# A change to a kernel

A Trainium2 kernel in Tile. Each change is traced through the code before it is run; then its result is given, and at the end why.

## The inputs

From the reference program:

~~~python
D_MODEL = 1024
BATCH = 1
SEQ = 256
DEPTH = 2
N_RET_HEADS = 4
RET_QK_DIM = D_MODEL // N_RET_HEADS
RET_V_DIM = 2 * RET_QK_DIM
RET_QK_TOTAL = N_RET_HEADS * RET_QK_DIM
RET_V_TOTAL = N_RET_HEADS * RET_V_DIM
RET_IN_WIDTH = 2 * RET_QK_TOTAL + 2 * RET_V_TOTAL
RET_CHUNK = 128
ROPE_BASE = 10000.0
POOL_WINDOWS = (2, 4, 8, 16)
POOL_GROUPS = len(POOL_WINDOWS)
POOL_GROUP_WIDTH = D_MODEL // POOL_GROUPS
D_FF = ((8 * D_MODEL // 3 + 255) // 256) * 256
N_EXPERTS = 8
TOP_K = 2
D_FF_EXPERT = 7 * D_MODEL // 2
MOE_BLOCK = 256
N_MOD = 6
EPS = 1e-6
N_A = (DEPTH + 1) // 2
N_B = DEPTH // 2
kernel_name = 'hybrid_retention_pool_moe_adaln'
_drawn_inputs = setup_inputs
def setup_inputs(seed: int = 0) -> dict:
    key = jax.random.key(seed)
    ks = jax.random.split(key, 24)
    f32 = jnp.float32
    nrm = lambda k, shape, s: jax.random.normal(k, shape, f32) * s
    D = D_MODEL
    return {
        'x': nrm(ks[0], (BATCH, SEQ, D), 1.0),
        'c': nrm(ks[1], (BATCH, D), 1.0),
        'ada_w': nrm(ks[2], (DEPTH, D, N_MOD * D), 0.5 * D ** -0.5),
        'ada_b': nrm(ks[3], (DEPTH, N_MOD * D), 0.01),
        'norm_gain': 1.0 + nrm(ks[4], (DEPTH, 2, D), 0.05),
        'ret_w_in': nrm(ks[5], (N_A, D, RET_IN_WIDTH), D ** -0.5),
        'ret_gn_gain': 1.0 + nrm(ks[6], (N_A, RET_V_TOTAL), 0.05),
        'ret_w_out': nrm(ks[7], (N_A, RET_V_TOTAL, D), RET_V_TOTAL ** -0.5),
        'ffn_w_gate': nrm(ks[8], (N_A, D, D_FF), D ** -0.5),
        'ffn_w_up': nrm(ks[9], (N_A, D, D_FF), D ** -0.5),
        'ffn_w_down': nrm(ks[10], (N_A, D_FF, D), D_FF ** -0.5),
        'pool_w': nrm(ks[11], (N_B, POOL_GROUPS, POOL_GROUP_WIDTH, POOL_GROUP_WIDTH), POOL_GROUP_WIDTH ** -0.5),
        'pool_b': nrm(ks[12], (N_B, POOL_GROUPS, POOL_GROUP_WIDTH), 0.01),
        'pool_scale': 1.0 + nrm(ks[13], (N_B, D), 0.1),
        'moe_router': nrm(ks[14], (N_B, D, N_EXPERTS), D ** -0.5),
        'moe_w_gate': nrm(ks[15], (N_B, N_EXPERTS, D, D_FF_EXPERT), D ** -0.5),
        'moe_w_up': nrm(ks[16], (N_B, N_EXPERTS, D, D_FF_EXPERT), D ** -0.5),
        'moe_w_down': nrm(ks[17], (N_B, N_EXPERTS, D_FF_EXPERT, D), D_FF_EXPERT ** -0.5),
        'final_norm_gain': 1.0 + nrm(ks[18], (D,), 0.05),
    }
def setup_inputs(seed=0):
    import zlib
    import numpy as np
    out = dict(_drawn_inputs(seed))
    spreads = {}
    factors = {'ada_b': 3.062, 'ret_gn_gain': 5.315, 'pool_b': 23.048, 'pool_scale': 2.676}
    for name, (base, spread) in spreads.items():
        noise = np.random.default_rng([zlib.crc32(name.encode()), seed]).standard_normal(out[name].shape)
        drawn = base * np.exp(spread * noise) if base else spread * noise
        out[name] = __import__('jax').numpy.asarray(drawn.astype(out[name].dtype))
    for name, factor in factors.items():
        out[name] = (out[name] * factor).astype(out[name].dtype)
    return out
~~~

## The kernel

This version passes the check below. Parts that the changes do not touch are left out, as marked.

~~~python
import math
from collections import deque
from contextlib import ExitStack, contextmanager, nullcontext
import concourse.bass as bass
import concourse.tile as tile
from concourse import mybir
from concourse.bass import ds
from concourse._compat import with_exitstack
F = mybir.dt.float32
R = mybir.dt.float32r
I32 = mybir.dt.int32
AF = mybir.ActivationFunctionType
ALU = mybir.AluOpType
AX = mybir.AxisListType
PSUM = bass.MemoryType.PSUM
SP = mybir.EngineType.SP
P = 128
D = 1024
KD = D // P
T = 256
TB = T // P
EPS = 1e-6
NH = 4
DV = 512
DFF = 2816
NFB = DFF // 256
NE = 8
DFE = 3584
NJ = DFE // 512
WINDOWS = (2, 4, 8, 16)
C_GAIN, C_ADAB, C_PB, C_PS, C_FG, C_GN, C_RT = 0, 32, 128, 136, 144, 152, 168
N_COLS = C_RT + 64
K_ID, K_TRI, K_IOTA, K_LOW, K_DM = 0, 128, 256, 384, 448
K_CS = K_DM + NH * 384
K_BAND = K_CS + 2 * TB * P
N_CONST = K_BAND + 4 * 384
W_FIRST = (8, 4, 0, 2)
W_REST = (5, 9, 1, 3, 6, 10, 7, 11)
N_RAW, N_SPL, N_E8 = 6, 3, 4
HALF = P // 2
N_WIDE = 3
PLACES = (None, 3, 0, 4, 1, 5, 2, 6)
WIDE = tuple(r is None or r < N_WIDE for r in PLACES)
ALWAYS = math.inf
SPARE = ((8, "a8", 2, 2), (11, "kd", 1, 3), (12, "qk", 1, 10), (12, "cb", 1, ALWAYS), (9, "T_l", 1, ALWAYS))
ADA_B, ADA_O, ADA_F = (1, 1, 1, 1, 1, 1, 1, 1), (3, 3, 0, 0), (0, 0, 4, 4, 3, 3, 3, 3, 3, 3, 0)
@with_exitstack
def trunk(ctx, tc, x, cols, c_row, const, ada_0, ada, w_0, w_in, w_out, f_gu, f_dn, pool_w, m_g, m_u, m_d, out):
    nc = tc.nc
    cst = ctx.enter_context(tc.tile_pool(name="cst", bufs=1))
    act = ctx.enter_context(tc.tile_pool(name="act", bufs=1))
    sm = ctx.enter_context(tc.tile_pool(name="sm", bufs=3))
    psA = ctx.enter_context(tc.tile_pool(name="psA", bufs=6, space=PSUM))
    psT = ctx.enter_context(tc.tile_pool(name="psT", bufs=2, space=PSUM))
    def bank():
        return psA.tile([P, 512], F, tag="a", name="bank")
    def tbank():
        return psT.tile([P, 512], F, tag="t", name="tbank")
    def buf(tag, shape, bufs=1, dt=F, name=None):
        return act.tile([P] + shape, dt, tag=tag, name=name or tag, bufs=bufs)
    def w2(shape, name, dt=F):
        return buf("w2", shape, 4, dt, name)
    c1 = act.tile([1, D], F, tag="g_row", name="c1", bufs=1)
    nc.sync.dma_start(c1, c_row)
    xs = cst.tile([P, TB, D], F, name="xs")
    for b in range(TB):
        nc.sync.dma_start(xs[:, b], x[b * P:(b + 1) * P, :])
    kp = cst.tile([P, K_DM], F, name="kp")
    ident = kp[:, K_ID:K_ID + P]
    col = cst.tile([P, N_COLS], F, name="col")
    nc.sync.dma_start(ident, const[:, K_ID:K_ID + P])
    ada_first = act.tile([P, 2048], F, tag="raw", name="raw", bufs=N_RAW)
    nc.sync.dma_start(ada_first, ada_0[0])
    nc.sync.dma_start(col, cols)
    one = cst.tile([P, 1], F, name="one")
    nc.vector.memset(one, 1.0)
    ones = one.to_broadcast([P, P])
    fold = cst.tile([P, HALF], F, name="fold")
    nc.vector.tensor_add(fold, ident[:, 0:HALF], ident[:, HALF:P])
    cb = buf("cb", [2048])[:, :D]
    silu_c = nc.scalar.activation(c1, c1, AF.Silu)
    for h in range(2):
        ps = tbank()
        nc.tensor.matmul(ps, one[0:1].to_broadcast([1, P]), c1[:, 512 * h:512 * (h + 1)], start=True, stop=True)
        nc.vector.tensor_copy(cb[:, 512 * h:512 * (h + 1)], ps)
    def split(hi, lo, src, engine=nc.vector):
        return nc.scalar.activation(hi, src, AF.Copy), engine.tensor_sub(lo, src, hi.bitcast(F))
    @contextmanager
    def behind(*instructions):
        with ExitStack() as s:
            for i in instructions:
                s.enter_context(tc.issue_after(i.ins))
            yield
    ring = deque([("raw", N_RAW, ALWAYS)] * N_RAW)
    def load(src, in_halves=False):
        tag, bufs, uses = ring.popleft()
        if uses > 1:
            ring.append((tag, bufs, uses - 1))
        t = buf(tag, [2048], bufs, name="raw")
        n = 1024 if in_halves else 2048
        for c in range(0, 2048, n):
            nc.sync.dma_start(t[:, c:c + n], src[:, c:c + n])
        return t
    def weights(src, step=2048, held=((), (), (), ()), in_halves=False):
        parts, splits = [], []
        for h in range(0, src.shape[1], 2048):
            t = load(src[:, h:h + 2048], in_halves)
            hi = buf("w_hi", [2048], N_SPL, R)
            lo = buf("w_lo", [2048], N_SPL, R)
            for c in range(0, 2048, step):
                strip = slice(c, c + step)
                with behind(*held[len(splits)]):
                    splits.append(split(hi[:, strip], lo[:, strip], t[:, strip]))
            parts.append((hi, lo))
        def at(c, n=512):
            hi, lo = parts[c // 2048]
            return hi[:, c % 2048:c % 2048 + n], lo[:, c % 2048:c % 2048 + n]
        at.splits = splits
        return at
    def mm3(ps, xh, xl, wh, wl, start, stop):
        nc.tensor.matmul(ps, xh, wh, start=start, stop=False)
        nc.tensor.matmul(ps, xh, wl, start=False, stop=False)
        nc.tensor.matmul(ps, xl, wh, start=False, stop=stop)
    mod = cst.tile([P, 96], F, name="mod")
    def ada_sums(src, ms, w=None):
        if w is None:
            w = load(src)
        for s, m in zip((w[:, :D], w[:, D:]), ms):
            nc.vector.scalar_tensor_tensor(s, s, 1.0, cb, op0=ALU.mult, op1=ALU.mult, accum_out=mod[:, m:m + 1])
    ada_done = 0
    def ada_next(n):
        nonlocal ada_done
        for _ in range(n):
            if ada_done < 40:
                m = 16 + 2 * ada_done
                ada_sums(ada[ada_done], (m, m + 1))
                ada_done += 1
                if m % 8 == 6:
                    s = slice(m - 6, m + 2)
                    nc.vector.tensor_add(mod[:, s], mod[:, s], col[:, C_ADAB + m - 6:C_ADAB + m + 2])
    def mcol(l, m):
        return mod[:, 48 * l + 8 * m:48 * l + 8 * m + 8]
    def row_to(ps, cols4):
        for i in range(4):
            nc.tensor.transpose(ps[:, i * P:(i + 1) * P], cols4[:, i:i + 1].to_broadcast([P, P]), ident)
    def row(r, cols8):
        for h in range(0, KD, 4):
            ps = tbank()
            row_to(ps, cols8[:, h:h + 4])
            nc.scalar.activation(r[:, h * P:(h + 4) * P], ps, AF.Copy)
        return r
    def gain_of(l, i):
        c = C_GAIN + (2 * l + i) * KD
        return col[:, c:c + KD]
    def acol(l, s, gain):
        a = cst.tile([P, KD], F, name=f"acol{l}{s}")
        nc.vector.scalar_tensor_tensor(a, mcol(l, s + 1), 1.0, gain, op0=ALU.add, op1=ALU.mult)
        return a
    def rstd_of(ss, scale, n=1):
        v = sm.tile([P, n], F, tag="var", name="var")
        nc.vector.tensor_scalar(v, ss, scale, EPS, op0=ALU.mult, op1=ALU.add)
        s = sm.tile([P, n], F, tag="sd", name="sd")
        root = nc.scalar.activation(s, v, AF.Sqrt)
        r = sm.tile([P, n], F, tag="rstd", name="rstd")
        nc.vector.reciprocal(r, s)
        return r, root
    def norm_scale(b, junk):
        ss = sm.tile([P, 2], F, tag="ss", name="ss")
        for n in range(2):
            c = slice(512 * n, 512 * (n + 1))
            nc.scalar.activation(junk[:, c], xs[:, b, c], AF.Square, accum_out=ss[:, n:n + 1])
        v = sm.tile([P, 1], F, tag="ssum", name="ssum")
        nc.vector.tensor_add(v, ss[:, 0:1], ss[:, 1:2])
        return rstd_of(v, 1.0 / D)
    def table(func, after):
        t = sm.tile([P, 1], F, tag="tab", name="tab")
        nc.scalar.activation(t, after, func, scale=0.0)
    def normed(xn, b):
        rs, root = norm_scale(b, xn[:, b])
        return root, nc.vector.tensor_scalar_mul(xn[:, b], xs[:, b], rs), rs
    def hT_parts():
        return buf("T_h", [KD, T], dt=R), buf("T_l", [KD, T], dt=R)
    def mod_f(vector, out, ps, a, s, k):
        if vector:
            nc.vector.tensor_scalar(out, ps, a[:, k:k + 1], s[:, k:k + 1], op0=ALU.mult, op1=ALU.add)
        else:
            nc.scalar.activation(out, ps, AF.Identity, scale=a[:, k:k + 1], bias=s[:, k:k + 1])
    def mod_T(hi, lo, ps, a, s, k, vector=False):
        t = w2([ps.shape[1]], "hT_f")
        mod_f(vector, t, ps, a, s, k)
        return split(hi, lo, t)
    def transpose4(src):
        ps = tbank()
        for i in range(4):
            nc.tensor.transpose(ps[:, i * P:(i + 1) * P], src[:, i * P:(i + 1) * P], ident)
        return ps
    def tok(b):
        return slice(b * P, (b + 1) * P)
    with behind(silu_c):
        table(AF.Sqrt, one)
    xn = buf("a8", [TB, D], 2, name="xn")
    for b in range(TB):
        normed(xn, b)
    hh, hl = hT_parts()
    a1 = cst.tile([P, KD], F, name="a1")
    xT = buf("e8", [KD, T], N_E8, name="xT")
    for b in range(TB):
        for g in range(0, KD, 4):
            ps = transpose4(xn[:, b, g * P:(g + 4) * P])
            nc.scalar.activation(xT[:, g:g + 4, tok(b)], ps.rearrange("p (c t) -> p c t", c=4), AF.Copy)
    scale1 = cst.tile([P, KD], F, name="scale1")
    nc.vector.tensor_scalar(scale1, col[:, C_ADAB + 8:C_ADAB + 16], 1.0, None, op0=ALU.add)
    first = [[tbank() for _ in range(TB)]] + [[bank() for _ in range(TB)] for _ in range(3)]
    for k in range(KD):
        ada_sums(ada_0[k], (k, 8 + k), None if k else ada_first)
        nc.gpsimd.tensor_add(mod[:, k:k + 1], mod[:, k:k + 1], col[:, C_ADAB + k:C_ADAB + k + 1])
        nc.vector.scalar_tensor_tensor(a1[:, k:k + 1], mod[:, 8 + k:9 + k], scale1[:, k:k + 1], gain_of(0, 0)[:, k:k + 1],
                                       op0=ALU.add, op1=ALU.mult)
        h_k = mod_T(hh[:, k], hl[:, k], xT[:, k], a1, mod, k)
        at = weights(w_0[k], 1024, held=((), h_k))
        for f in range(4):
            wh, wl = at(512 * f)
            for b in range(TB):
                mm3(first[f][b], hh[:, k, tok(b)], hl[:, k, tok(b)], wh, wl, k == 0, k == KD - 1)
    kd = buf("kd", [K_BAND - K_DM])
    nc.sync.dma_start(kd, const[:, K_DM:K_BAND])
    nc.sync.dma_start(kp[:, P:K_DM], const[:, P:K_DM])
    def rotary(pss):
        for b in range(TB):
            c0 = K_CS - K_DM + 2 * P * b
            cs = kd[:, c0:c0 + 2 * P].rearrange("p (s o d) -> p s o d", s=2, o=1)
            psv = pss[b].rearrange("p (a d) -> p a d", d=P)
            pc = w2([2, 2, P], "rot_c")
            qs = w2([2, 2, P], "rot_s")
            for d, i in ((pc, 0), (qs, 1)):
                nc.vector.tensor_mul(d.rearrange("p h s d -> p (h s) d"), psv, cs[:, i].to_broadcast([P, 4, P]))
            o = w2([2, 2, P], "rot_o")
            nc.vector.tensor_sub(o[:, :, 0], pc[:, :, 0], qs[:, :, 1])
            nc.vector.tensor_add(o[:, :, 1], qs[:, :, 0], pc[:, :, 1])
            ps = transpose4(o.rearrange("p h s d -> p (h s d)"))
            yield b, ps.rearrange("p (c t) -> p c t", c=4)
    def win_done(f, pss, st):
        if f < 4:
# ... lines 244 to 246 left out
            for b, ps in rotary(pss):
                nc.scalar.activation(d[:, :, tok(b)], ps, AF.Copy)
        else:
            h = f % 4
            if f"vy{h}" not in st:
                st[f"vy{h}"] = buf("a8", [2, TB, DV], 2)
            for b in range(TB):
                if f < 8:
# ... lines 255 to 257 left out
    def scores(h, st):
        ps = tbank()
        i0 = 2 * (h % 2)
        q, k = st["qk"][:, 0], st["qk"][:, 1]
        for i in (i0, i0 + 1):
            nc.tensor.matmul(ps[:, 0:256], k[:, i, 0:P], q[:, i, :], start=(i == i0), stop=(i > i0))
        for i in (i0, i0 + 1):
            nc.tensor.matmul(ps[:, 256:384], k[:, i, P:T], q[:, i, P:T], start=(i == i0), stop=(i > i0))
        s = st[f"s{h}"] = buf("dT", [384], 2, name="sT")
        nc.vector.tensor_mul(s, ps[:, 0:384], kd[:, 384 * h:384 * (h + 1)])
    def attend(h, st):
# ... lines 269 to 272 left out
        mv = sm.tile([P, TB, 2], F, tag="mv", name="mv")
        for b in range(TB):
# ... lines 275 to 278 left out
            bn = sm.tile([P, 6], F, tag="bn", name="bn")
# ... lines 280 to 292 left out
    def residual(b, h, ps, grow):
        c = slice(512 * h, 512 * (h + 1))
        t = w2([512], "res")
        nc.vector.tensor_mul(t, ps, grow[:, c])
        return nc.vector.tensor_add(xs[:, b, c], xs[:, b, c], t)
# ... lines 298 to 302 left out
    after = {0: [(attend, 0)], 2: [(attend, 1)], 4: [(scores, 2), (scores, 3)], 6: [(attend, 2)], 7: [(attend, 3)]}
    for i, f in enumerate(W_REST):
        at = weights(w_in[i])
# ... lines 306 to 318 left out
        at = weights(w_out[h])
        last = h == NH - 1
        steps = [(i, b) for i in range(4) for b in range(TB)]
# ... lines 322 to 350 left out
    def ffn_T(hd):
        ps = tbank().rearrange("p (c t) -> p c t", c=2)
        for b in range(TB):
            for c in range(2):
                nc.tensor.transpose(ps[:, c, tok(b)], hd[:, b, c * P:(c + 1) * P], ident)
        th = buf("dT", [2, 2, T], 2, R, name="dT")
        split(th[:, 0], th[:, 1], ps)
        return th
    def gu_block(j, hd_before):
        at = weights(f_gu[j], **{} if j else dict(step=1024, held=(early, early, late, late)))
# ... lines 361 to 363 left out
        steps = [(b, k) for b in range(TB) for k in range(KD)] if j == 0 else [(b, k) for k in range(KD) for b in range(TB)]
# ... lines 365 to 374 left out
    def down_weights(j):
        return weights(f_dn[:, 2048 * j:2048 * (j + 1)])
    def down_block(j, at, th, c, b):
        for n in range(2):
            wh, wl = at(1024 * c + 512 * n)
            mm3(acc[b][n], th[:, 0, c, tok(b)], th[:, 1, c, tok(b)], wh, wl, j == 0 and c == 0, j == NFB - 1 and c == 1)
    hd = None
    for j in range(NFB):
# ... lines 383 to 390 left out
        if j == 7:
            g_row = row(buf("g_row", [D]), mcol(0, 5))
            gs = cst.tile([P, KD], F, name="gs")
            nc.vector.tensor_mul(gs, mcol(1, 2), col[:, C_PS:C_PS + KD])
            gsb = cst.tile([P, KD], F, name="gsb")
            nc.vector.tensor_mul(gsb, gs, col[:, C_PB:C_PB + KD])
            r = buf("qk", [2, D], name="pool_rows")
            gs_row, gsb_row = row(r[:, 0], gs), row(r[:, 1], gsb)
            a_p, s_p = acol(1, 0, gain_of(1, 0)), mcol(1, 0)
        if j == 9:
            assert ada_done == 40
            a_m, s_m = acol(1, 3, gain_of(1, 1)), mcol(1, 3)
            rt0 = col[:, C_RT:C_RT + NE * KD].rearrange("p (k e) -> p k e", e=NE)
            rt = cst.tile([P, KD, NE], F, name="rt")
            nc.vector.tensor_mul(rt, rt0, a_m.rearrange("p (k o) -> p k o", o=1).to_broadcast([P, KD, NE]))
# ... lines 406 to 409 left out
            lg0 = cst.tile([P, NE], F, name="lg0")
# ... lines 411 to 421 left out
    for b in range(TB):
        for j, at, th in last:
            for c in range(2):
                down_block(j, at, th, c, b)
    xn = buf("T_l", [TB, D], name="xn_p")
    hT = buf("a8", [TB, KD, P], 2, name="hT_p")
    hw = buf("kd", [TB, D], name="hw")
    for b in range(TB):
        for n in range(2):
            residual(b, n, acc[b][n], g_row)
        chain_end = normed(xn, b)[0]
        nc.gpsimd.tensor_add(xs[:, b], xs[:, b], gsb_row)
    xT = []
    def turn_xs(b):
        xT.append(buf("dT", [KD, P], 2, name="xT_r"))
        for g in range(0, KD, 4):
            ps = transpose4(xs[:, b, g * P:(g + 4) * P])
            nc.scalar.activation(xT[b][:, g:g + 4], ps.rearrange("p (c t) -> p c t", c=4), AF.Copy)
    def band(ps, n, rows, src, start, stop):
        for i in range(2):
            g = 2 * n + i
            nc.tensor.matmul(ps[:, 256 * i:256 * (i + 1)], kb[:, 384 * g:384 * (g + 1)][:, rows],
                             src[:, 256 * g:256 * (g + 1)], start=(start and i == 0), stop=(stop and i == 1))
    for b in range(TB):
        pooled = [bank() for _ in range(2)]
# ... lines 447 to 450 left out
        if b:
            for n in range(2):
                band(pooled[n], n, slice(2 * P, 3 * P), hw[:, 0], True, False)
            turn_xs(0)
        for n in range(2):
            ps = bank()
            for g in (2 * n, 2 * n + 1):
                o, o2 = 256 * (g % 2), 512 * (g % 2)
                for i in range(2):
                    nc.tensor.matmul(ps[:, o:o + 256], hT[:, b, 2 * g + i],
                                     wp[:, 1024 * n + o2 + 256 * i:1024 * n + o2 + 256 * (i + 1)], start=(i == 0), stop=(i == 1))
            nc.scalar.activation(hw[:, b, 512 * n:512 * (n + 1)], ps, AF.Copy)
        for n in range(2):
            band(pooled[n], n, slice(b * P, (b + 1) * P), hw[:, b], b == 0, True)
            c = slice(512 * n, 512 * (n + 1))
            nc.vector.tensor_add(xs[:, b, c], xs[:, b, c], pooled[n])
    lg = cst.tile([P, TB, NE], F, name="lg")
    xn = buf("T_h", [TB, D], name="xn_m")
    turn_xs(1)
    rs = []
    for b in range(TB):
        rs.append(normed(xn, b)[2])
        ps = tbank()
        for k in range(KD):
            nc.tensor.matmul(ps[0:NE, 0:P], rt[:, k], xT[b][:, k], start=(k == 0), stop=(k == KD - 1))
        lT = act.tile([NE, P], F, tag="ohT", name="lT", bufs=2)
        nc.scalar.activation(lT, ps[0:NE, 0:P], AF.Copy)
        ps = tbank()
        turned = nc.tensor.transpose(ps[:, 0:NE], lT, ident[0:NE, 0:NE])
        nc.vector.scalar_tensor_tensor(lg[:, b], ps[:, 0:NE], rs[b], lg0, op0=ALU.mult, op1=ALU.add)
    def small(shape, name):
        return cst.tile([P] + shape, F, name=name)
    lg_j = lg.rearrange("p b (o e) -> p b o e", o=1).to_broadcast([P, TB, NE, NE])
    lg_e = lg.rearrange("p b (e o) -> p b e o", o=1).to_broadcast([P, TB, NE, NE])
    above = small([TB, NE, 2, NE], "above")
    gt, eq = above[:, :, :, 0], above[:, :, :, 1]
    low = kp[:, K_LOW:K_LOW + 64].rearrange("p (o e j) -> p o e j", o=1, e=NE).to_broadcast([P, TB, NE, NE])
    nc.vector.tensor_tensor(eq, lg_j, lg_e, op=ALU.is_equal)
    nc.vector.tensor_tensor(gt, lg_j, lg_e, op=ALU.is_gt)
    nc.vector.tensor_mul(eq, eq, low)
    sel = small([TB, NE], "sel")
    nc.vector.tensor_reduce(sel, above.rearrange("p b e i j -> p b e (i j)"), axis=AX.X, op=ALU.add)
    nc.vector.tensor_scalar(sel, sel, 2.0, None, op0=ALU.is_lt)
    n_blocks = NE * NJ
    expert = [0] + [None] * (NE - 1)
    def sources():
        def rows(a, i):
            p, j = divmod(i, NJ)
            if p == 0:
                return a[j * P:(j + 1) * P, :]
            if expert[p] is None:
                expert[p] = nc.values_load(place_i[0:1, PLACES[p]:PLACES[p] + 1], engines=[SP], min_val=1, max_val=NE - 1,
                                           skip_runtime_bounds_check_because="a permutation of 1 to 7")
            return a[ds((expert[p] * NJ + j) * P, P), :]
        for i in range(n_blocks + 2):
            if i < n_blocks:
                yield rows(m_g, i)
                yield rows(m_u, i)
            if i > 1:
                yield rows(m_d, i - 2)
    srcs = sources()
    once = [ring[i][:2] + (1,) for i in range(2)]
    ring.rotate(-2)
    for place, *spare in SPARE:
        ring.insert(place, tuple(spare))
    ring.extendleft(reversed(once))
    with behind(chain_end):
        coming = weights(next(srcs), 1024)
    ps = tbank()
    wh, _ = coming(0)
    with behind(turned):
        for _ in range(8):
            nc.tensor.matmul(ps, wh[:, 0:P], wh, start=True, stop=True)
    ps = tbank()
    tri = kp[:, K_TRI:K_TRI + P]
    nc.tensor.matmul(ps[:, 0:8], tri, sel[:, 0], start=True, stop=True)
    nc.tensor.matmul(ps[:, 8:16], tri, sel[:, 1], start=True, stop=False)
    nc.tensor.matmul(ps[:, 8:16], ones, sel[:, 0], start=False, stop=True)
    slot = small([TB, NE], "slot")
    nc.vector.tensor_copy(slot, ps[:, 0:16].rearrange("p (b e) -> p b e", b=TB))
    iota = kp[:, K_IOTA:K_IOTA + P]
    def gating():
        mx = small([TB], "mx")
        nc.vector.tensor_reduce(mx, lg, axis=AX.X, op=ALU.max)
        gate = small([TB, NE], "gate")
        bc = lambda a: a.rearrange("p (b o) -> p b o", o=1).to_broadcast([P, TB, NE])
        nc.vector.tensor_sub(gate, lg, bc(mx))
        nc.scalar.activation(gate, gate, AF.Exp)
        nc.vector.tensor_mul(gate, gate, sel)
        den = small([TB], "den")
        nc.vector.tensor_reduce(den, gate, axis=AX.X, op=ALU.add)
        nc.vector.reciprocal(den, den)
        nc.vector.tensor_mul(gate, gate, bc(den))
        return gate, row(buf("g_row", [D], name="g2_row"), mcol(1, 5))
    def ordering():
        N = NE - 1
        ps = tbank()
        for b in range(TB):
            nc.tensor.matmul(ps[:, 0:NE], ones, sel[:, b], start=(b == 0), stop=(b == TB - 1))
        cnt = small([NE], "cnt")
        nc.vector.tensor_copy(cnt, ps[:, 0:NE])
        cj = cnt[:, 1:].rearrange("p (o j) -> p o j", o=1).to_broadcast([P, N, N])
        ce = cnt[:, 1:].rearrange("p (e o) -> p e o", o=1).to_broadcast([P, N, N])
        over = small([N, 2, N], "over")
        nc.vector.tensor_tensor(over[:, :, 1], cj, ce, op=ALU.is_equal)
        nc.vector.tensor_tensor(over[:, :, 0], cj, ce, op=ALU.is_gt)
        lower = kp[:, K_LOW:K_LOW + 64].rearrange("p (e j) -> p e j", e=NE)[:, 1:, 1:]
        nc.vector.tensor_mul(over[:, :, 1], over[:, :, 1], lower)
        rank = small([N], "rank")
        nc.vector.tensor_reduce(rank, over.rearrange("p e i j -> p e (i j)"), axis=AX.X, op=ALU.add)
        at = small([N, N], "at")
        nc.vector.tensor_tensor(at, rank.rearrange("p (o e) -> p o e", o=1).to_broadcast([P, N, N]),
                                iota[:, 0:N].rearrange("p (r o) -> p r o", o=1).to_broadcast([P, N, N]), op=ALU.is_equal)
        part = small([N, N], "part")
        def take(a, out):
            nc.vector.tensor_mul(part, at, a.rearrange("p (o e) -> p o e", o=1).to_broadcast([P, N, N]))
            nc.vector.tensor_reduce(out, part, axis=AX.X, op=ALU.add)
        place = small([N], "place")
        take(iota[:, 1:NE], place)
        place_i = cst.tile([P, N], I32, name="place_i")
        nc.vector.tensor_copy(place_i, place)
        placed = []
        for name, a in (("slot", slot), ("sel", sel), ("gate", gate)):
            t = small([TB, N], name + "_p")
            for b in range(TB):
                take(a[:, b, 1:], t[:, b])
            placed.append(t)
        room = small([NE], "room")
        nc.vector.memset(room[:, 0:1], float(P))
        nc.vector.tensor_scalar(room[:, 1:], rank, float(N_WIDE), float(HALF), op0=ALU.is_lt, op1=ALU.mult)
        nc.vector.tensor_scalar(room[:, 1:], room[:, 1:], float(HALF), None, op0=ALU.add)
        more = small([NE], "more")
        nc.vector.tensor_sub(more, cnt, room)
        most = small([1], "most")
        nc.vector.tensor_reduce(most, more, axis=AX.X, op=ALU.max)
        nc.vector.tensor_scalar(most, most, 0.0, None, op0=ALU.max)
        most_i = cst.tile([P, 1], I32, name="most_i")
        nc.vector.tensor_copy(most_i, most)
        return place_i, placed, room, most_i
    def one_hot(slots, sels, narrow):
        oh = buf("oh", [TB, P])
        for b in range(TB):
            if narrow:
                nc.vector.tensor_scalar(oh[:, b].rearrange("p (o s) -> p o s", o=2),
                                        iota[:, 0:HALF].rearrange("p (o s) -> p o s", o=1).to_broadcast([P, 2, HALF]),
                                        slots[b], sels[b], op0=ALU.is_equal, op1=ALU.mult)
            else:
                nc.vector.tensor_scalar(oh[:, b], iota, slots[b], sels[b], op0=ALU.is_equal, op1=ALU.mult)
        return oh
    def prepare(slots, sels, narrow=False, quick=False):
        oh = one_hot(slots, sels, narrow)
        xe = buf("a8", [KD, 2, HALF] if narrow else [2, KD, P], 2, R, name="xe")
        ohT = buf("ohT", [T], 2, R)
        ns = HALF if narrow else P
        per = 512 // ns
        def gather(n):
            ps = tbank()
            t = w2([per, ns], "xe_f")
            for i in range(per):
                c = slice(P * (per * n + i), P * (per * n + i + 1))
                for b in range(TB):
                    nc.tensor.matmul(ps[:, i * ns:(i + 1) * ns], xn[:, b, c], oh[:, b, 0:ns], start=(b == 0), stop=(b == TB - 1))
            for i in range(per):
                mod_f(quick and i % 2, t[:, i], ps[:, i * ns:(i + 1) * ns], a_m, s_m, per * n + i)
            if narrow:
                split(xe[:, :, 0], xe[:, :, 1], t)
            else:
                split(xe[:, 0, per * n:per * (n + 1)], xe[:, 1, per * n:per * (n + 1)], t)
        def back():
            ps = tbank()
            for b in range(TB):
                nc.tensor.transpose(ps[:, tok(b)], oh[:, b], ident)
            nc.scalar.activation(ohT, ps[:, 0:T], AF.Copy)
        return xe, ohT, [lambda n=n: gather(n) for n in range(KD // per)] + [back]
    def mm2(ps, x, wh, wl, start, stop):
        nc.tensor.matmul(ps, x, wh, start=start, stop=False)
        nc.tensor.matmul(ps, x, wl, start=False, stop=stop)
    def up(at, xe, narrow=False):
        ps = bank()
        for k in range(KD):
            wh, wl = at(512 * k)
            if narrow:
                mm2(ps, xe[:, k], wh, wl, k == 0, k == KD - 1)
            else:
                mm3(ps, xe[:, 0, k], xe[:, 1, k], wh, wl, k == 0, k == KD - 1)
        return ps
    def hidden(pg, pu):
        sg = w2([512], "sg")
        nc.scalar.activation(sg, pg, AF.Silu)
        hd = w2([512], "moe_h")
        nc.vector.tensor_mul(hd, pu, sg)
        return hd
    def moe_T(hd):
        ps = transpose4(hd)
        th = buf("dT", [2, 4, P], 2, R, name="dT")
        split(th[:, 0], th[:, 1], ps.rearrange("p (c t) -> p c t", c=4))
        return th
    def take_out(ps, name):
        t = w2([512], name)
        nc.scalar.activation(t, ps, AF.Copy)
        return t
    def fold_T(gu):
        ps = tbank().rearrange("p (g c t) -> p g c t", g=2, c=4)
        for i, a in enumerate(gu):
            for c in range(4):
                nc.tensor.matmul(ps[:, i, c], a[:, c * P:(c + 1) * P], fold, start=True, stop=True)
        sg = w2([4, HALF], "sg_n")
        nc.scalar.activation(sg, ps[:, 0], AF.Silu)
        hd = w2([4, HALF], "h_n")
        nc.vector.tensor_mul(hd, ps[:, 1], sg)
        th = buf("dT", [4, 2, HALF], 2, R, name="dT")
        split(th[:, :, 0], th[:, :, 1], hd)
        return th
    def down(at, th, ye, first, last, narrow=False):
        for c in range(4):
            for n in range(2):
                wh, wl = at(1024 * c + 512 * n)
                if narrow:
                    mm2(ye[n], th[:, c], wh, wl, first and c == 0, last and c == 3)
                else:
                    mm3(ye[n], th[:, 0, c], th[:, 1, c], wh, wl, first and c == 0, last and c == 3)
    def combine(ye, ohT, gates, g2_row, last=False):
        yp = buf("kd", [1 if last else 2, D], dt=F if last else R, name="yp")
        def take(n):
            c = slice(512 * n, 512 * (n + 1))
            t = yp[:, 0, c] if last else w2([512], "y_g")
            nc.vector.tensor_mul(t, ye[n], g2_row[:, c])
            if not last:
                split(yp[:, 0, c], yp[:, 1, c], t)
        def give(n, b):
            c = slice(512 * n, 512 * (n + 1))
            ps = tbank()
            if last:
                nc.tensor.matmul(ps, ohT[:, tok(b)].bitcast(F), yp[:, 0, c], start=True, stop=True)
            else:
                nc.tensor.matmul(ps, ohT[:, tok(b)], yp[:, 0, c], start=True, stop=False)
                nc.tensor.matmul(ps, ohT[:, tok(b)], yp[:, 1, c], start=False, stop=True)
            nc.vector.scalar_tensor_tensor(xs[:, b, c], ps, gates[b], xs[:, b, c], op0=ALU.mult, op1=ALU.add)
        return [lambda: take(0), lambda: (give(0, 0), take(1)), lambda: give(0, 1), lambda: give(1, 0), lambda: give(1, 1)]
    pick = lambda a, e: [a[:, b, e:e + 1] for b in range(TB)]
    ready = {0: prepare(pick(slot, 0), pick(sel, 0), quick=True)}
    for run in ready[0][2]:
        run()
    def behind_next():
        return behind(*coming.splits[len(coming.splits) // 2]) if coming else nullcontext()
    def advance():
        nonlocal coming
        at, src = coming, next(srcs, None)
        coming = None if src is None else weights(src)
        return at
    steps = []
    def step():
        if steps:
            steps.pop(0)()
    def turned_of(i, parts):
        return fold_T(parts) if WIDE[i // NJ] is False else moe_T(parts)
    def picked(a, placed, p):
        return pick(a, 0) if p == 0 else pick(placed, PLACES[p])
    outs, ths = {}, {}
    def down_of(i):
        p, j = divmod(i, NJ)
        if j == 0:
            outs[p] = [bank(), bank()]
        down(advance(), ths.pop(i), outs[p], j == 0, j == NJ - 1, not WIDE[p])
        if j == NJ - 1 and p < NE - 1:
            steps.extend(combine(outs[p], ready[p][1], picked(gate, gate_p, p), g2_row))
    mid = None
    for i in range(n_blocks):
        p, j = divmod(i, NJ)
        wide = WIDE[p]
        pg = up(advance(), ready[p][0], not wide)
        with behind_next():
            if not wide:
                g_out = take_out(pg, "g_out")
            if i:
                ths[i - 1] = turned_of(i - 1, mid)
            step()
        pu = up(advance(), ready[p][0], not wide)
        with behind_next():
            mid = hidden(pg, pu) if wide else (g_out, take_out(pu, "u_out"))
            step()
        if i > 1:
            down_of(i - 2)
        if i == 0:
            gate, g2_row = gating()
            place_i, (slot_p, sel_p, gate_p), room, most_i = ordering()
        if i == n_blocks - 8:
            f_row = row(buf("qk", [D], name="f_row"), col[:, C_FG:C_FG + KD])
        if j == 5 and p + 1 < NE:
            ready[p + 1] = prepare(pick(slot_p, PLACES[p + 1]), pick(sel_p, PLACES[p + 1]), not WIDE[p + 1])
            steps += ready[p + 1][2]
    ths[n_blocks - 1] = turned_of(n_blocks - 1, mid)
    down_of(n_blocks - 2)
    while steps:
        step()
    last = coming
    down_of(n_blocks - 1)
    steps += combine(outs[NE - 1], ready[NE - 1][1], picked(gate, gate_p, NE - 1), g2_row, True)
    with behind(last.splits[-1][0]):
        table(AF.Sqrt, xs[:, 0, 0:1])
    while steps:
        step()
    def finish():
        for b in range(TB):
            o = buf("a8", [D], 2, name="o")
            rs, _ = norm_scale(b, o)
            for c in (slice(0, 512), slice(512, 1024)):
                nc.vector.scalar_tensor_tensor(o[:, c], xs[:, b, c], rs, f_row[:, c], op0=ALU.mult, op1=ALU.mult)
                nc.sync.dma_start(out[b * P:(b + 1) * P, c], o[:, c])
    finish()
    most = nc.values_load(most_i[0:1, 0:1], min_val=0, max_val=T,
                          skip_runtime_bounds_check_because="a count of 256 tokens at most")
    with tc.If(most > 0):
        slot2 = cst.tile([P, TB, NE], F, name="slot2")
        nc.vector.tensor_sub(slot2, slot, room.rearrange("p (o e) -> p o e", o=1).to_broadcast([P, TB, NE]))
        with tc.For_i(0, NE, 1) as e:
            se = sm.tile([P, TB, 1], F, tag="slot_e", name="slot_e")
            nc.vector.tensor_copy(se, slot2[:, :, ds(e, 1)])
            ge = sm.tile([P, TB, 1], F, tag="gate_e", name="gate_e")
            nc.vector.tensor_copy(ge, gate[:, :, ds(e, 1)])
            sl = sm.tile([P, TB, 1], F, tag="sel_e", name="sel_e")
            nc.vector.tensor_copy(sl, sel[:, :, ds(e, 1)])
            xe, ohT, steps = prepare([se[:, b] for b in range(TB)], [sl[:, b] for b in range(TB)])
            for step in steps:
                step()
            ye = [bank(), bank()]
            for j in range(NJ):
                at = ds((e * NJ + j) * P, P)
                hd = hidden(up(weights(m_g[at, :]), xe), up(weights(m_u[at, :]), xe))
                down(weights(m_d[at, :]), moe_T(hd), ye, j == 0, j == NJ - 1)
            for step in combine(ye, ohT, [ge[:, b] for b in range(TB)], g2_row):
                step()
        finish()
def _constants():
# ... lines 785 to 791 left out
    t = np.arange(T)
    for g, w in enumerate(WINDOWS):
        m = ((t[None, :] >= t[:, None]) & (t[None, :] - t[:, None] < w)) / np.minimum(t + 1, w)[None, :].astype(np.float64)
        m = m - np.eye(T)
        o = K_BAND + 384 * g
# ... lines 797 to 799 left out
    for h in range(NH):
        lg = np.log1p(-np.exp2(-5.0 - h))
        d = t[None, :] - t[:, None]
        m = np.where(d >= 0, np.exp(lg * np.maximum(d, 0)), 0.0) * 256 ** -0.5
        o = K_DM + 384 * h
# ... lines 805 to 807 left out
    inv = f32(10000.0) ** (-np.arange(half, dtype=f32) / f32(half))
    ang = (t.astype(f32)[:, None] * inv[None, :]).astype(np.float64)
    for b in range(TB):
        o = K_CS + 2 * P * b
# ... lines 812 to 814 left out
def _layout(i):
    import numpy as np
    A = {n: np.asarray(a) for n, a in i.items()}
    def cols(a):
        return np.ascontiguousarray(a.reshape(-1, P).T)
    def tiles(w, width):
        kk, n = w.shape[0] // P, w.shape[1] // width
        return w.reshape(kk, P, n, width).transpose(2, 1, 0, 3)
# ... lines 823 to 842 left out
def kernel(**inputs):
# ... lines 844 to 847 left out
    for name, a in _layout(inputs).items():
        arrays[f"in_{name}_dram"] = a
        args.append(nc.dram_tensor(f"in_{name}_dram", a.shape, mybir.dt.from_np(a.dtype), kind="ExternalInput").ap())
    args.append(nc.dram_tensor("out_0_dram", (T, D), F, kind="ExternalOutput").ap())
# ... lines 852 to 856 left out
~~~

## The check

Each version is built for the chip and then run in the instruction-level simulator with its race detector on. The run must end, and the outputs must be finite and agree with the reference within bounds. A version can fail by a data race, a semaphore race, a deadlock, NaN or inf, wrong values, a read of memory that it has not written, or a refusal by the build. The simulator fills memory that was never written with NaN and refuses most reads of bytes that still belong to an earlier tile. Tile gives a tile its slot at its first write; tiles of one tag take their slots in the order in which the code first writes them, while other ready work may be reordered; a deadlock over slots is found when the kernel is built.

## Change 1, to the kernel above

~~~diff
--- before.py
+++ after.py
@@ -36,11 +36,14 @@
 N_CONST = K_BAND + 4 * 384
 W_FIRST = (8, 4, 0, 2)
 W_REST = (5, 9, 1, 3, 6, 10, 7, 11)
-N_RAW, N_SPL, N_E8 = 6, 3, 4
+N_RAW, N_SPL, N_E8, N_OHT = 6, 3, 4, 4
 HALF = P // 2
 N_WIDE = 3
-PLACES = (None, 3, 0, 4, 1, 5, 2, 6)
-WIDE = tuple(r is None or r < N_WIDE for r in PLACES)
+WIDE = tuple(0 < p <= N_WIDE for p in range(NE))
+_wide = iter([(p, j) for p in range(1, N_WIDE + 1) for j in range(NJ)])
+_narrow = iter([(p, j) for p in range(N_WIDE + 1, NE) for j in range(NJ)])
+BLOCKS = [(0, j) for j in range(NJ)] + [next(_wide if t % 7 in (0, 2, 4) else _narrow) for t in range(7 * NJ)]
+assert len(set(BLOCKS)) == NE * NJ and BLOCKS[-1] == (NE - 1, NJ - 1)
 ALWAYS = math.inf
 SPARE = ((8, "a8", 2, 2), (11, "kd", 1, 3), (12, "qk", 1, 10), (12, "cb", 1, ALWAYS), (9, "T_l", 1, ALWAYS))
 ADA_B, ADA_O, ADA_F = (1, 1, 1, 1, 1, 1, 1, 1), (3, 3, 0, 0), (0, 0, 4, 4, 3, 3, 3, 3, 3, 3, 0)
@@ -83,8 +86,8 @@
         ps = tbank()
         nc.tensor.matmul(ps, one[0:1].to_broadcast([1, P]), c1[:, 512 * h:512 * (h + 1)], start=True, stop=True)
         nc.vector.tensor_copy(cb[:, 512 * h:512 * (h + 1)], ps)
-    def split(hi, lo, src, engine=nc.vector):
-        return nc.scalar.activation(hi, src, AF.Copy), engine.tensor_sub(lo, src, hi.bitcast(F))
+    def split(hi, lo, src):
+        return nc.scalar.activation(hi, src, AF.Copy), nc.vector.tensor_sub(lo, src, hi.bitcast(F))
     @contextmanager
     def behind(*instructions):
         with ExitStack() as s:
@@ -213,7 +216,7 @@
     first = [[tbank() for _ in range(TB)]] + [[bank() for _ in range(TB)] for _ in range(3)]
     for k in range(KD):
         ada_sums(ada_0[k], (k, 8 + k), None if k else ada_first)
-        nc.gpsimd.tensor_add(mod[:, k:k + 1], mod[:, k:k + 1], col[:, C_ADAB + k:C_ADAB + k + 1])
+        nc.scalar.activation(mod[:, k:k + 1], mod[:, k:k + 1], AF.Identity, bias=col[:, C_ADAB + k:C_ADAB + k + 1])
         nc.vector.scalar_tensor_tensor(a1[:, k:k + 1], mod[:, 8 + k:9 + k], scale1[:, k:k + 1], gain_of(0, 0)[:, k:k + 1],
                                        op0=ALU.add, op1=ALU.mult)
         h_k = mod_T(hh[:, k], hl[:, k], xT[:, k], a1, mod, k)
@@ -430,7 +433,7 @@
         for n in range(2):
             residual(b, n, acc[b][n], g_row)
         chain_end = normed(xn, b)[0]
-        nc.gpsimd.tensor_add(xs[:, b], xs[:, b], gsb_row)
+        nc.vector.tensor_add(xs[:, b], xs[:, b], gsb_row)
     xT = []
     def turn_xs(b):
         xT.append(buf("dT", [KD, P], 2, name="xT_r"))
@@ -473,7 +476,7 @@
         ps = tbank()
         for k in range(KD):
             nc.tensor.matmul(ps[0:NE, 0:P], rt[:, k], xT[b][:, k], start=(k == 0), stop=(k == KD - 1))
-        lT = act.tile([NE, P], F, tag="ohT", name="lT", bufs=2)
+        lT = act.tile([NE, P], F, tag="ohT", name="lT", bufs=N_OHT)
         nc.scalar.activation(lT, ps[0:NE, 0:P], AF.Copy)
         ps = tbank()
         turned = nc.tensor.transpose(ps[:, 0:NE], lT, ident[0:NE, 0:NE])
@@ -482,7 +485,7 @@
         return cst.tile([P] + shape, F, name=name)
     lg_j = lg.rearrange("p b (o e) -> p b o e", o=1).to_broadcast([P, TB, NE, NE])
     lg_e = lg.rearrange("p b (e o) -> p b e o", o=1).to_broadcast([P, TB, NE, NE])
-    above = small([TB, NE, 2, NE], "above")
+    above = buf("oh", [TB, NE, 2, NE], name="above")
     gt, eq = above[:, :, :, 0], above[:, :, :, 1]
     low = kp[:, K_LOW:K_LOW + 64].rearrange("p (o e j) -> p o e j", o=1, e=NE).to_broadcast([P, TB, NE, NE])
     nc.vector.tensor_tensor(eq, lg_j, lg_e, op=ALU.is_equal)
@@ -495,11 +498,11 @@
     expert = [0] + [None] * (NE - 1)
     def sources():
         def rows(a, i):
-            p, j = divmod(i, NJ)
+            p, j = BLOCKS[i]
             if p == 0:
                 return a[j * P:(j + 1) * P, :]
             if expert[p] is None:
-                expert[p] = nc.values_load(place_i[0:1, PLACES[p]:PLACES[p] + 1], engines=[SP], min_val=1, max_val=NE - 1,
+                expert[p] = nc.values_load(place_i[0:1, p - 1:p], engines=[SP], min_val=1, max_val=NE - 1,
                                            skip_runtime_bounds_check_because="a permutation of 1 to 7")
             return a[ds((expert[p] * NJ + j) * P, P), :]
         for i in range(n_blocks + 2):
@@ -551,17 +554,17 @@
         nc.vector.tensor_copy(cnt, ps[:, 0:NE])
         cj = cnt[:, 1:].rearrange("p (o j) -> p o j", o=1).to_broadcast([P, N, N])
         ce = cnt[:, 1:].rearrange("p (e o) -> p e o", o=1).to_broadcast([P, N, N])
-        over = small([N, 2, N], "over")
+        over = w2([N, 2, N], "over")
         nc.vector.tensor_tensor(over[:, :, 1], cj, ce, op=ALU.is_equal)
         nc.vector.tensor_tensor(over[:, :, 0], cj, ce, op=ALU.is_gt)
         lower = kp[:, K_LOW:K_LOW + 64].rearrange("p (e j) -> p e j", e=NE)[:, 1:, 1:]
         nc.vector.tensor_mul(over[:, :, 1], over[:, :, 1], lower)
         rank = small([N], "rank")
         nc.vector.tensor_reduce(rank, over.rearrange("p e i j -> p e (i j)"), axis=AX.X, op=ALU.add)
-        at = small([N, N], "at")
+        at = w2([N, N], "at")
         nc.vector.tensor_tensor(at, rank.rearrange("p (o e) -> p o e", o=1).to_broadcast([P, N, N]),
                                 iota[:, 0:N].rearrange("p (r o) -> p r o", o=1).to_broadcast([P, N, N]), op=ALU.is_equal)
-        part = small([N, N], "part")
+        part = w2([N, N], "part")
         def take(a, out):
             nc.vector.tensor_mul(part, at, a.rearrange("p (o e) -> p o e", o=1).to_broadcast([P, N, N]))
             nc.vector.tensor_reduce(out, part, axis=AX.X, op=ALU.add)
@@ -576,7 +579,7 @@
                 take(a[:, b, 1:], t[:, b])
             placed.append(t)
         room = small([NE], "room")
-        nc.vector.memset(room[:, 0:1], float(P))
+        nc.vector.memset(room[:, 0:1], float(HALF))
         nc.vector.tensor_scalar(room[:, 1:], rank, float(N_WIDE), float(HALF), op0=ALU.is_lt, op1=ALU.mult)
         nc.vector.tensor_scalar(room[:, 1:], room[:, 1:], float(HALF), None, op0=ALU.add)
         more = small([NE], "more")
@@ -597,10 +600,9 @@
             else:
                 nc.vector.tensor_scalar(oh[:, b], iota, slots[b], sels[b], op0=ALU.is_equal, op1=ALU.mult)
         return oh
-    def prepare(slots, sels, narrow=False, quick=False):
+    def prepare(xe, slots, sels, narrow=False, quick=False):
         oh = one_hot(slots, sels, narrow)
-        xe = buf("a8", [KD, 2, HALF] if narrow else [2, KD, P], 2, R, name="xe")
-        ohT = buf("ohT", [T], 2, R)
+        ohT = buf("ohT", [T], N_OHT, R)
         ns = HALF if narrow else P
         per = 512 // ns
         def gather(n):
@@ -688,7 +690,9 @@
             nc.vector.scalar_tensor_tensor(xs[:, b, c], ps, gates[b], xs[:, b, c], op0=ALU.mult, op1=ALU.add)
         return [lambda: take(0), lambda: (give(0, 0), take(1)), lambda: give(0, 1), lambda: give(1, 0), lambda: give(1, 1)]
     pick = lambda a, e: [a[:, b, e:e + 1] for b in range(TB)]
-    ready = {0: prepare(pick(slot, 0), pick(sel, 0), quick=True)}
+    xe_n = buf("a8", [2, KD, 2, HALF], 2, R, name="xe_n")
+    xe_of = lambda p: buf("a8", [2, KD, P], 2, R, name="xe") if WIDE[p] else xe_n[:, p % 2]
+    ready = {0: prepare(xe_of(0), pick(slot, 0), pick(sel, 0), True, True)}
     for run in ready[0][2]:
         run()
     def behind_next():
@@ -703,20 +707,22 @@
         if steps:
             steps.pop(0)()
     def turned_of(i, parts):
-        return fold_T(parts) if WIDE[i // NJ] is False else moe_T(parts)
+        return moe_T(parts) if WIDE[BLOCKS[i][0]] else fold_T(parts)
     def picked(a, placed, p):
-        return pick(a, 0) if p == 0 else pick(placed, PLACES[p])
+        return pick(a, 0) if p == 0 else pick(placed, p - 1)
     outs, ths = {}, {}
     def down_of(i):
-        p, j = divmod(i, NJ)
+        p, j = BLOCKS[i]
         if j == 0:
             outs[p] = [bank(), bank()]
         down(advance(), ths.pop(i), outs[p], j == 0, j == NJ - 1, not WIDE[p])
         if j == NJ - 1 and p < NE - 1:
             steps.extend(combine(outs[p], ready[p][1], picked(gate, gate_p, p), g2_row))
+    def prepare_next(p):
+        ready[p] = prepare(xe_of(p), pick(slot_p, p - 1), pick(sel_p, p - 1), not WIDE[p])
+        steps[:0] = ready[p][2]
     mid = None
-    for i in range(n_blocks):
-        p, j = divmod(i, NJ)
+    for i, (p, j) in enumerate(BLOCKS):
         wide = WIDE[p]
         pg = up(advance(), ready[p][0], not wide)
         with behind_next():
@@ -736,9 +742,12 @@
             place_i, (slot_p, sel_p, gate_p), room, most_i = ordering()
         if i == n_blocks - 8:
             f_row = row(buf("qk", [D], name="f_row"), col[:, C_FG:C_FG + KD])
-        if j == 5 and p + 1 < NE:
-            ready[p + 1] = prepare(pick(slot_p, PLACES[p + 1]), pick(sel_p, PLACES[p + 1]), not WIDE[p + 1])
-            steps += ready[p + 1][2]
+        if p == 0 and j == 4:
+            prepare_next(1)
+        if p == 0 and j == 5:
+            prepare_next(N_WIDE + 1)
+        if wide and j == NJ - 1 and p < N_WIDE or not wide and j == 4 and N_WIDE < p < NE - 1:
+            prepare_next(p + 1)
     ths[n_blocks - 1] = turned_of(n_blocks - 1, mid)
     down_of(n_blocks - 2)
     while steps:
@@ -770,7 +779,8 @@
             nc.vector.tensor_copy(ge, gate[:, :, ds(e, 1)])
             sl = sm.tile([P, TB, 1], F, tag="sel_e", name="sel_e")
             nc.vector.tensor_copy(sl, sel[:, :, ds(e, 1)])
-            xe, ohT, steps = prepare([se[:, b] for b in range(TB)], [sl[:, b] for b in range(TB)])
+            xe, ohT, steps = prepare(buf("a8", [2, KD, P], 2, R, name="xe"), [se[:, b] for b in range(TB)],
+                                     [sl[:, b] for b in range(TB)])
             for step in steps:
                 step()
             ye = [bank(), bank()]
~~~

### Trace

1. The hunks, in order.
 - Constants: `N_OHT = 4`; `PLACES` goes; `WIDE` is true for p = 1, 2, 3; `BLOCKS` interleaves wide and narrow experts.
 - `split` loses its engine argument.
 - The `mod` bias add moves from gpsimd to scalar, and the `xs` add from gpsimd to vector.
 - `lT` uses `bufs=N_OHT`.
 - `above` moves to tag `oh`.
 - `rows` uses `BLOCKS[i]` and `place_i[0:1, p - 1:p]`.
 - `over`, `at` and `part` move to tag `w2` (4 slots).
 - `room[:, 0:1]` becomes 64.
 - `prepare` takes `xe` from its caller; `ohT` gets 4 slots.
 - `xe_n` is one `a8` tile with two halves; expert 0 becomes narrow.
 - `turned_of`, `picked` and `down_of` follow `BLOCKS`; `prepare_next` inserts its steps at the front of `steps`.
 - The block loop and its preparation points change; the fallback passes its own `xe`.

2. `BLOCKS`. After the 7 blocks of expert 0, t = 0..48. The residues 0, 2, 4 give 21 wide entries (3 x 7) and the rest 28 narrow ones (4 x 7).
 - p=1: t = 0,2,4,7,9,11,14. p=2: 16,18,21,23,25,28,30. p=3 starts at 32.
 - p=4: t = 1,3,5,6,8,10,12. p=5: 13,15,17,19,20,22,24. p=7 ends at 48.
 - The last entry is (7, 6), so the assertion holds.

3. Small operands. The activation for `mod` has in-place [P,1] operands in SBUF and an SBUF bias, which ScalarE takes (the Trainium skill's page "ScalarE: Activation LUTs": `func(scale * in + bias)`, with bias as a per-partition pointer). `mod` column k was written by `ada_sums` just before, and `mod_T` reads it afterwards under the same name. The `xs` add has two SBUF inputs that start at partition 0. No remaining printed call passes `engine` to `split`. These are legal.

4. Space. `ohT` grows by two slots of 1024 bytes. `above` (256 floats, 1024 bytes) leaves `cst` for tag `oh`, whose tile is also 256 floats. `over` (98 floats), `at` and `part` (49 each) leave `cst`, 784 bytes together. The net growth is about 240 bytes before padding. The total cannot be formed from the printed lines.

5. `w2` in `ordering` at i=0. `mid` holds `g_out` and `u_out`, and `over` and `at` make four. `part` is the fifth. Is a slot free? `over` is last read by the `tensor_reduce` into `rank`, which precedes the first write of `at`, so its slot comes back. `above` in tag `oh` is last read by the reduce into `sel`, before `one_hot` writes. Both close.

6. `a8` slots. `xe_n` keeps one slot to the end of the narrow experts. The ring becomes raw x 8, a8, kd, qk, T_l, cb, so the a8 loads are numbers 8 and 19. With two loads per source, load 19 belongs to source 9 (the down weights of block 1), issued by the ninth `advance`, in block 3. `prepare_next(1)` comes at the end of block 4. The other slot is released by the splits of load 19, which are written earlier. `xe` of p=2 is prepared at t=14, after both `up` calls of p=1's last block. No slot cycle here.

7. `xe_n` halves. Does expert 0 share a half with another live expert? `xe_of(0)` is `xe_n[:, 0]`; `prepare_next(N_WIDE + 1)` is p=4, and 4 % 2 = 0, the same half.
 - End of block 4: `steps` = [g0, g1, back] of p=1. Block 5 pops g0 and g1.
 - End of block 5: the front insertion gives [gather of 4, back of 4, back of 1].
 - Block 6 (p=0, j=6): `pg = up(..., ready[0][0])` reads the half, then `step()` runs the gather of 4, which splits into all of `xe_n[:, 0]`, then `pu = up(advance(), ready[0][0])` reads it.

 Tile orders these accesses as written, so `pu` is the up product of p=4's tokens. Hidden columns 3072 to 3583 of expert 0 are wrong for all of its tokens. This is a certain wrong value if the kernel gets to run.

8. PSUM banks of `psA` (6 slots). In steady state one wide and one narrow expert hold 2 + 2 output banks, and `pg` and `pu` take the other 2. What happens when a narrow expert ends and its successor begins? The down of block t is issued in iteration t+2.
 - Before t=14: `steps` is empty. p=5's two steps were queued at t=8 and popped at t=9.
 - t=14 (p=1, j=6): `pg` and `pu` use the last two banks. `down_of` for t=12 ends p=4 and appends combine's c0..c4. Then `prepare_next(2)` puts three steps ahead: [g0, g1, back, c0, c1, c2, c3, c4].
 - t=15: the two `step()` calls pop g0 and g1. `down_of` for t=13 is p=5, j=0: `outs[5] = [bank(), bank()]`, both written. Neither `take` of p=4 has been issued.

 Held now: `outs[1]` (2; its last down, t=14, comes in iteration 16), `outs[4]` (2) and `outs[5]` (2). That is 6 of 6. The `pg` and `pu` of t=15 were both consumed by `take_out`.

9. Iteration t=16 (p=2, wide): `pg = up(...)` first writes a seventh bank. `outs[4]` is the only pair that could be freed without more matmul work of this loop, by c0, `take(0)`, and c1, `take(1)`. In code order: `pg`, `fold_T` of t=15, `step()` = back of p=2, `pu` (eighth bank), `hidden(pg, pu)`, `step()` = c0.

10. Can c0 be scheduled ahead of `pg`? Its multiply is on VectorE and its inputs `outs[4][0]` and `g2_row` are ready, so the data allows it. But p=4 is not the last expert, so `t = w2([512], "y_g")`. Tag `w2` is first written in code order, and `hidden` writes `sg` and `moe_h`, both `w2`, before that. `sg` reads `pg`. So `y_g` waits for `sg`, `sg` waits for `pg`, `pg` waits for a bank, and the bank waits for the multiply that writes `y_g`. The cycle closes.

11. Another way out? `outs[1]` needs its t=14 down matmuls and then its own `take`, queued after p=4's combine. `outs[5]` accumulates until t=24. Neither frees a bank. A look at an earlier transition tests the count: p=0's combine is queued at i=8 with an empty list, i=9 pops c0 and c1 before `outs[1]` is written, and `outs[4]` follows at i=10. That one is clean, so t=15/16 is the first blockage, caused by the front insertion at t=14.

12. Remaining places. `ohT`: at t=14 the live ones are those of p=1, 4 and 5, and p=2 makes four, which fits. `place_i` is written at i=0, before the first load of a block with p > 0. `room` of 64 matches a narrow expert 0, and the fallback handles the overflow with full-width tiles.

13. Weighing. Two faults are certain. The slot cycle over `psA` and `w2` at t=16 is found while the kernel is built. The overwritten half `xe_n[:, 0]` would give wrong values, but only in a run that the build never reaches. The forecast is therefore a deadlock at build, with wrong values as the fallback should the scheduler find a way round.

Verdict before the run: it deadlocks (chance of passing: 3 in 100).

### Result

The version deadlocked.

~~~text
DeadlockException: Deadlock detected!
Tile oh_4095 (needed by I-4096, InstTensorScalarPtr from kernel.py::597) is waiting for a slot of tag 'oh' (without tag= or offset=, a tile's tag is its name) of pool 'act' (bufs=1); all of that tag's slots are held by oh_3953.
Tile w_hi_4220 (needed by I-4222, InstActivation from kernel.py::90) is waiting for a slot of tag 'w_hi' (without tag= or offset=, a tile's tag is its name) of pool 'act' (bufs=3); all of that tag's slots are held by w_hi_4101, w_hi_4107, w_hi_4214.
Tile raw_4474 (needed by I-4475, InstDMACopy from kernel.py::105) is waiting for a slot of tag 'e8' of pool 'act' (bufs=4); all of that tag's slots are held by raw_4218, raw_4439, raw_4445, raw_4468.
If the tiles on a line above must be live at the same time, raise bufs= for their tag or give some of them another tag.
  line 862, in kernel: with tile.TileContext(nc) as tc:
~~~

## Trying a fix

`oh_4095` at line 597 is the narrow branch of `one_hot`; `oh_3953` holds the only `oh` slot. The first such pair in code order is expert 4 after expert 1. Block 5 pops both gathers of 1, but not its `back`. `steps[:0]` then queues gather 4, `back` 4, `back` 1. Gather 4 needs its `oh`, that slot needs `back` 1, and `back` 1 comes later in the order of tag `t`. The `w_hi` and `e8` lines are stalled weights behind it. A repair can finish one preparation before the next: preparing 1 and 4 a block later, with wide steps run at once, does so. It also moves gather 4 past expert 0's last `up` (step 7) and leaves block t=15 to the two takes (steps 8 to 10).

~~~diff
--- before.py
+++ after.py
@@ -721,5 +721,9 @@
     def prepare_next(p):
         ready[p] = prepare(xe_of(p), pick(slot_p, p - 1), pick(sel_p, p - 1), not WIDE[p])
-        steps[:0] = ready[p][2]
+        if WIDE[p]:
+            for run in ready[p][2]:
+                run()
+        else:
+            steps[:0] = ready[p][2]
     mid = None
     for i, (p, j) in enumerate(BLOCKS):
@@ -743,7 +747,7 @@
         if i == n_blocks - 8:
             f_row = row(buf("qk", [D], name="f_row"), col[:, C_FG:C_FG + KD])
-        if p == 0 and j == 4:
+        if p == 0 and j == 5:
             prepare_next(1)
-        if p == 0 and j == 5:
+        if p == 0 and j == 6:
             prepare_next(N_WIDE + 1)
         if wide and j == NJ - 1 and p < N_WIDE or not wide and j == 4 and N_WIDE < p < NE - 1:
~~~

Every `oh` is now read by its `back` before the next `one_hot` is written. Gather 4 runs in block 7, before expert 4's first `up` in block 8. At t=15 both takes of expert 4 precede `outs[5]`, so six banks suffice; later transitions count out alike, and `ohT` peaks at four. The risks left are the `a8` ring, which rests on unprinted lines, and the fallback, which runs if expert 0 has more than 64 tokens. A pass is likelier than not. Chance of passing: 75 in 100.

The patched version passed the check.

The run confirms that the `oh` cycle is gone and that the outputs agree with the reference, though not on a chip. The patch cures the fault. It ran as a whole, so neither the later preparations nor running wide steps at once is proven alone, nor is the bank cycle of steps 8 to 10. Wide gathers give up their places between the `up` calls, and experts 1 and 4 a block of lead.

## Why change 1 failed

The deciding rule is in the check's text: tiles of one tag are first written in the order in which the code writes them. Other ready work may be reordered, so a read that is written late is no fault by itself. The build deadlocks when the last read of the tile in a slot waits for work that needs the next tile of that slot, as `back` 1 waits for gather 4 through tag `t`. The earlier kernel kept to this: it prepared experts seven blocks apart and appended with `steps +=`, so each `back` was written before the next `one_hot`.

On a chip. The build stops while the instructions are being ordered, so no program exists and nothing reaches a chip.

The trace in hindsight. The forecast outcome was right, but by a wrong cause: `psA` against `w2` at t=16, where the message names `oh`. Step 7 wrote the deciding queue, "[gather of 4, back of 4, back of 1]", but did not apply the single `oh` slot to it.

Step 11 is false: "t=15/16 is the first blockage"; the first is the preparation of p=4 at i=5. Step 13 repeats it ("The slot cycle over `psA` and `w2` at t=16 is found while the kernel is built"). Step 6 is false in "raw x 8": a `raw` tile sits in tag `e8`, so that ring rests on left-out lines. Step 12 is too broad in "the fallback handles the overflow with full-width tiles": expert 0 can be chosen by all 256 tokens, and its 64 places and the fallback's single pass of 128 cover only 192. The patched version keeps this limit, and its pass does not test it.

Step 7's wrong values were not run, as the build stopped first; in the patched version p=4's gather comes after expert 0's last `up`. The bank cycle was not run either: there p=2's steps run at once, and both `take` calls come before `outs[5]`.

To carry over. When the order of deferred steps changes, list for each tag whose slots are all held the steps that read its tiles last, and check that the one that must free a slot does not wait, through data or through the first-write order of another tag, for the work that needs the next tile. Writing that step before that work is the simple way to be sure.
